# A change to a kernel

A Trainium2 kernel in Tile for eight cores. Each change is traced through the code before it is run; then its result is given, and at the end why.

## The inputs

From the reference program:

~~~python
D_MODEL = 2048
BATCH = 1
SEQ = 512
DEPTH = 1
CTX_LEN = 256
GRID_W = 64
N_MIXERS = 2
N_HEADS = 16
HEAD_DIM = D_MODEL // N_HEADS
WIN_ROWS = 8
WIN_COLS = 16
Q_COLS = 16
K_COLS = Q_COLS + WIN_COLS
POOL_WINDOWS = (2, 4, 8, 16)
N_POOL_GROUPS = len(POOL_WINDOWS)
POOL_GROUP = D_MODEL // N_POOL_GROUPS
D_FF = -(-8 * D_MODEL // (3 * 256)) * 256
N_ADA = 6
LN_EPS = 1e-5
DN_ALPHA = (2 * DEPTH) ** 0.25
DN_BETA = (8 * DEPTH) ** -0.25
N_NA_LAYERS = len([i for i in range(DEPTH) if i % N_MIXERS == 0])
N_POOL_LAYERS = DEPTH - N_NA_LAYERS
kernel_name = "hybrid_natten_pool_deepnorm_dit"
_drawn_inputs = setup_float32
def setup_float32(seed: int = 0) -> dict:
    key = jax.random.key(0)
    ks = jax.random.split(key, 20)
    f32 = jnp.float32
    def nrm(k, shape, s):
        return jax.random.normal(k, shape, f32) * s
    v_scale = jnp.concatenate([jnp.ones((2 * D_MODEL,), f32), jnp.full((D_MODEL,), DN_BETA, f32)])
    return {
        "x": nrm(ks[0], (BATCH, SEQ, D_MODEL), 1.0),
        "c": nrm(ks[1], (BATCH, D_MODEL), 1.0),
        "ctx": nrm(ks[2], (BATCH, CTX_LEN, D_MODEL), 1.0),
        "c_ctx": nrm(ks[3], (D_MODEL,), 1.0),
        "ada_w": nrm(ks[4], (DEPTH, D_MODEL, N_ADA * D_MODEL), 0.5 * D_MODEL ** -0.5),
        "ada_b": nrm(ks[5], (DEPTH, N_ADA * D_MODEL), 0.02),
        "ln_mix_g": 1.0 + nrm(ks[6], (DEPTH, D_MODEL), 0.02),
        "ln_mix_b": nrm(ks[7], (DEPTH, D_MODEL), 0.02),
        "ln_ffn_g": 1.0 + nrm(ks[8], (DEPTH, D_MODEL), 0.02),
        "ln_ffn_b": nrm(ks[9], (DEPTH, D_MODEL), 0.02),
        "na_w_qkv": nrm(ks[10], (N_NA_LAYERS, D_MODEL, 3 * D_MODEL), D_MODEL ** -0.5) * v_scale,
        "na_w_o": nrm(ks[11], (N_NA_LAYERS, D_MODEL, D_MODEL), DN_BETA * D_MODEL ** -0.5),
        "na_rpb": nrm(ks[12], (N_NA_LAYERS, N_HEADS, 2 * WIN_ROWS - 1, 2 * WIN_COLS - 1), 0.1),
        "pool_w": nrm(ks[13], (N_POOL_LAYERS, N_POOL_GROUPS, POOL_GROUP, POOL_GROUP), DN_BETA * POOL_GROUP ** -0.5),
        "pool_scale": 1.0 + nrm(ks[14], (N_POOL_LAYERS, D_MODEL), 0.05),
        "ffn_w_in": nrm(ks[15], (DEPTH, D_MODEL, 2 * D_FF), D_MODEL ** -0.5),
        "ffn_w_out": nrm(ks[16], (DEPTH, D_FF, D_MODEL), DN_BETA * D_FF ** -0.5),
    }
def setup_float32(seed=0):
    import zlib
    import numpy as np
    out = dict(_drawn_inputs(seed))
    spreads = {}
    factors = {'ctx': 7.255,
     'c_ctx': 3.069,
     'ada_b': 6.55,
     'ln_mix_g': 2.779,
     'ln_mix_b': 2.808,
     'ln_ffn_g': 23.764,
     'ln_ffn_b': 22.959,
     'na_rpb': 200.0}
    for name, (base, spread) in spreads.items():
        noise = np.random.default_rng([zlib.crc32(name.encode()), seed]).standard_normal(out[name].shape)
        drawn = base * np.exp(spread * noise) if base else spread * noise
        out[name] = __import__('jax').numpy.asarray(drawn.astype(out[name].dtype))
    for name, factor in factors.items():
        out[name] = (out[name] * factor).astype(out[name].dtype)
    return out
def setup_inputs():
    return {k: jnp.asarray(v).astype(jnp.bfloat16) for k, v in setup_float32(0).items()}
~~~

## The kernel

This version passes the check below.

~~~python
from contextlib import ExitStack
import concourse.bass as bass
from concourse import mybir
AXES = ("core_a", "core_b", "hbm")
GROUPS = [list(range(8))]
BF = mybir.dt.bfloat16
F32 = mybir.dt.float32
ACTF = mybir.ActivationFunctionType
ALU = mybir.AluOpType
ENG = mybir.EngineType
AX = mybir.AxisListType
ALPHA = 2.0 ** 0.25
EPS = 1e-5
NEG = -1e30
D = 2048
KT = 16
FF = 704
NWARM = 3
def input_shard_spec():
    return {
        "ctx": (None, None, AXES),
        "na_rpb": (None, AXES, None, None),
        "na_w_o": (None, None, AXES),
        "ffn_w_out": (None, AXES, None),
    }
def kernel(tc, ins, outs):
    nc = tc.nc
    out = outs[0]
    with ExitStack() as st:
        pp = st.enter_context(tc.sbuf_pool(name="persist", bufs=1))
        ps = st.enter_context(tc.psum_pool(name="psum", bufs=1))
        dp = st.enter_context(tc.tile_pool(name="dram", bufs=1, space=bass.MemoryType.DRAM))
        est = ExitStack()
        ep = est.enter_context(tc.sbuf_pool(name="early", bufs=1))
        def bank(shape, dt=F32, name="bk"):
            return ps.tile(shape, dt, tag="b", bufs=6, name=name)
        def abank(shape, dt=F32, name="ab"):
            return ps.tile(shape, dt, tag="a", bufs=2, name=name)
        st.enter_context(tc.manual_schedule(engines={ENG.PE, ENG.SP, ENG.Activation, ENG.DVE}))
        pid = nc.sync.partition_id()
        trig = []
        def behind(ins_, op, reason, cls=mybir.DependencyClass.NoSync):
            tc.add_manual_dep(ins_, op.ins.name, mybir.DependencyInfo(cls, mybir.DependencyReason.DATA), reason=reason)
        def xchg(dst, src, stream, after=None, **kw):
            with tc.collective(replica_groups=GROUPS, shared_outs=[dst], sems=1, stream=stream) as cc_:
                if after is not None:
                    behind(cc_.barrier_signals[0], after, "ready signal behind an urgent send")
                (recv,) = cc_.sems
                inc = cc_.remote_dma_broadcast_einops(dst, src, remote_sem=recv, **kw)
                trig.append(cc_.last_trigger)
                cc_.wait_inc(recv, inc, acquire=[dst])
        onesf = pp.tile([128, 128], F32, name="onesf")
        ident = pp.tile([128, 128], BF, name="ident")
        rep16 = pp.tile([16, 128], BF, name="rep16")
        blkq = pp.tile([128, 128], F32, name="blkq")
        ones_row = pp.tile([1, 128], BF, name="ones_row")
        epsc = pp.tile([128, 2], F32, name="epsc")
        neghalf = pp.tile([128, 1], F32, name="neghalf")
        pad = pp.tile([16, 2, 64], BF, name="pad")
        rpb = pp.tile([16, 2, 31], BF, name="rpb")
        mk16 = pp.tile([16, 3, 32], BF, name="mk16")
        c_sb = pp.tile([128, 2, 16], BF, name="c_sb")
        cs = ep.tile([128, 2, 256], BF, name="cs")
        nc.scalar.dma_start(out=cs[:], in_=ins["ctx"][0].rearrange("(t p) d -> p t d", p=128))
        nc.scalar.dma_start(out=c_sb[:, 0, :], in_=ins["c"][0].rearrange("(p t) -> p t", t=16))
        nc.scalar.dma_start(out=c_sb[:, 1, :], in_=ins["c_ctx"].rearrange("(p t) -> p t", t=16))
        nc.gpsimd.memset(rpb[:], 0.0)
        nc.gpsimd.memset(pad[:], 0.0)
        nc.gpsimd.memset(ones_row[:], 1.0)
        nc.gpsimd.memset(onesf[:], 1.0)
        nc.gpsimd.affine_select(out=ident[:], in_=onesf[:], pattern=[[1, 128]], compare_op=ALU.is_equal,
                                fill=0.0, base=0, channel_multiplier=-1)
        nc.gpsimd.affine_select(out=rep16[:], in_=onesf[0:16, :], pattern=[[0, 8], [1, 16]], compare_op=ALU.is_equal,
                                fill=0.0, base=0, channel_multiplier=-1)
        nc.gpsimd.memset(blkq[:], 1.0 / D)
        nc.gpsimd.affine_select(out=blkq[:], in_=blkq[:], pattern=[[-8, 16], [0, 8]], compare_op=ALU.is_ge,
                                fill=0.0, base=0, channel_multiplier=1)
        nc.gpsimd.affine_select(out=blkq[:], in_=blkq[:], pattern=[[8, 16], [0, 8]], compare_op=ALU.is_ge,
                                fill=0.0, base=7, channel_multiplier=-1)
        nc.gpsimd.memset(neghalf[:], -0.5)
        nc.gpsimd.memset(epsc[:, 0:1], 0.0)
        nc.gpsimd.memset(epsc[:, 1:2], EPS)
        nc.gpsimd.memset(mk16[:], 0.0)
        for s, j in ((0, 0), (1, 1), (2, 3)):
            m = mk16[:, s, :]
            if j == 1:
                nc.gpsimd.affine_select(out=m, in_=m, pattern=[[1, 32]], compare_op=ALU.is_ge, fill=NEG,
                                        base=0, channel_multiplier=-1)
                nc.gpsimd.affine_select(out=m, in_=m, pattern=[[-1, 32]], compare_op=ALU.is_ge, fill=NEG,
                                        base=15, channel_multiplier=1)
            elif j == 0:
                nc.gpsimd.affine_select(out=m, in_=m, pattern=[[1, 32]], compare_op=ALU.is_ge, fill=NEG,
                                        base=8, channel_multiplier=-1)
                nc.gpsimd.affine_select(out=m[:, 16:32], in_=m[:, 16:32], pattern=[[-1, 16]], compare_op=ALU.is_ge,
                                        fill=NEG, base=7 - 16, channel_multiplier=1)
            else:
                nc.gpsimd.affine_select(out=m[:, 0:16], in_=m[:, 0:16], pattern=[[1, 16]], compare_op=ALU.is_ge,
                                        fill=NEG, base=-8, channel_multiplier=-1)
                nc.gpsimd.affine_select(out=m, in_=m, pattern=[[-1, 32]], compare_op=ALU.is_ge, fill=NEG,
                                        base=23, channel_multiplier=1)
        nc.scalar.dma_start(out=rpb[1:16], in_=ins["na_rpb"][0].rearrange("h d x -> d h x"))
        nc.gpsimd.tensor_copy(pad[:, :, 17:48], rpb[:, :, ::-1])
        adaw = ins["ada_w"][0].rearrange("(p t) (s c) -> p t s c", t=16, s=6)
        adab = ins["ada_b"].rearrange("o (s c) -> o s c", s=6)
        cols = bass.ds(pid * 256, 256)
        ada1 = []
        def load_ada1(i):
            for s in range(2):
                t = ep.tile([128, 4, 256], BF, tag="ada", bufs=12, name="ada1")
                if i < 3:
                    nc.sync.dma_start(out=t[:], in_=adaw[:, 4 * i:4 * i + 4, s, cols])
                ada1.append(t)
            if i == 3:
                for u in range(2):
                    for s in range(2):
                        nc.sync.dma_start(out=ada1[6 + s][:, 2 * u:2 * u + 2],
                                          in_=adaw[:, 12 + 2 * u:14 + 2 * u, s, cols])
        xs = ep.tile([128, 4, 256], BF, name="xs")
        abrow = pp.tile([1, 2, 256], BF, name="abrow")
        accz = pp.tile([128, 4, 256], BF, name="accz")
        nc.gpsimd.memset(accz[:], 0.0)
        load_ada1(0)
        nc.sync.dma_start(out=xs[:], in_=ins["x"][0].rearrange("(t p) d -> p t d", p=128)[:, :, cols])
        load_ada1(1)
        load_ada1(2)
        nc.sync.dma_start(out=abrow[:], in_=adab[:, 0:2, cols])
        load_ada1(3)
        wq_d = ins["na_w_qkv"][0].rearrange("(k p) (s c) -> k p s c", p=128, s=3)
        wqkv = ep.tile([128, KT, 3, 256], BF, name="wqkv")
        KORD = [2 * R + i for i in range(2) for R in range(8)]
        wload = [nc.sync.dma_start(out=wqkv[:, kt], in_=wq_d[kt, :, :, cols]) for kt in KORD[:10]]
        scr = dp.tile([2, 16, 64], BF, name="scr")
        th = pp.tile([128, 2, 16], F32, name="th")
        nc.scalar.activation(th[:], c_sb[:], ACTF.Tanh, scale=0.5)
        nc.scalar.dma_start(out=scr[:].rearrange("h d x -> d h x"), in_=pad[:])
        bt = pp.tile([128, 2, 512], BF, name="bt")
        sap = scr[:]
        for h in range(2):
            nc.sync.dma_start(out=bt[:, h], in_=bass.AP(sap.tensor, sap.offset + 1024 * h + 49,
                                                        [[64, 8], [1, 16], [1, 512]]))
        for kt in KORD[10:]:
            nc.sync.dma_start(out=wqkv[:, kt], in_=wq_d[kt, :, :, cols])
        sc = pp.tile([128, 16, 2], BF, name="sc")
        s1 = pp.tile([128, 2, 16], F32, name="s1")
        nc.vector.scalar_tensor_tensor(s1[:], th[:], 1.0, c_sb[:], ALU.add, ALU.mult)
        nc.vector.tensor_scalar(sc[:].rearrange("p t v -> p v t"), s1[:], 0.5, None, ALU.mult)
        scf = pp.tile([128, 16], F32, name="scf")
        nc.vector.tensor_scalar(scf[:], s1[:, 0], 0.5, None, ALU.mult)
        onesb = pp.tile([128, 128], BF, name="onesb")
        nc.gpsimd.memset(onesb[:], 1.0)
        scz = pp.tile([128, 16, 32], BF, name="scz")
        nc.gpsimd.memset(scz[:], 0.0)
        nc.vector.tensor_copy(scz[:, :, 0:1], sc[:, :, 0:1])
        pm = abank([128, 2, 2, 2], name="pm")
        pts = [bank([128, 768], BF, name=f"pt{i}") for i in range(2)]
        first = True
        for t in range(16):
            for s in range(2):
                for i in range(2):
                    nc.tensor.matmul(pm[:, s, i], ada1[2 * (t // 4) + s][:, t % 4, i * 128:(i + 1) * 128], sc[:, t, :],
                                     start=first, stop=False, skip_group_check=True)
                    first = False
            if t == 7:
                for i in range(2):
                    for q in range(4):
                        nc.tensor.transpose(pts[i][:, q * 128:(q + 1) * 128], xs[:, q, i * 128:(i + 1) * 128],
                                            ident[:])
        for s in range(2):
            for i in range(2):
                nc.tensor.matmul(pm[:, s, i], abrow[:, s, i * 128:(i + 1) * 128], ones_row[:, 0:2],
                                 start=False, stop=True, skip_group_check=True)
        hx = [ep.tile([128, 8, 512], BF, name=f"hx{i}") for i in range(2)]
        hxcb = pp.tile([128, 2, 2048], BF, tag="hxc", bufs=1, name="hxcb")
        hxc = [hxcb[:, i].rearrange("p (R c) -> p R c", R=8) for i in range(2)]
        hm = [ep.tile([128, 512], BF, name=f"hm{i}") for i in range(2)]
        hc = [ep.tile([128, 256], BF, name=f"hc{i}") for i in range(2)]
        def x_copy(i, half):
            ho = hm[i][:].rearrange("p (o r c) -> p r o c", o=8, r=8)
            pi = pts[i][:, 0:512].rearrange("p (r o c) -> p r o c", r=8, o=8)
            o = slice(4 * half, 4 * half + 4)
            (nc.scalar.copy if half else nc.vector.tensor_copy)(ho[:, :, o], pi[:, :, o])
        def x_send(i):
            x_copy(i, 0)
            x_copy(i, 1)
            xchg(hx[i][:], hm[i][:], "j2" if i else "j0", repeat="R p f -> S p R f")
        x_copy(0, 0)
        x_copy(0, 1)
        xchg(hx[0][:, :, 0:256], hm[0][:, 0:256], "j0", repeat="R p f -> S p R f")
        mods = pp.tile([128, 8], F32, name="mods")
        mod = pp.tile([128, 8, 8], F32, name="mod")
        nc.scalar.copy(mods[:, 0:4], pm[:, 0].rearrange("p i v -> p (i v)"))
        mop = nc.vector.tensor_scalar(mods[:, 4:8], pm[:, 1].rearrange("p i v -> p (i v)"), 1.0, None, ALU.add)
        tc.add_manual_dep(wload[2].ins, mop.ins.name,
                          mybir.DependencyInfo(mybir.DependencyClass.Sync, mybir.DependencyReason.DATA),
                          reason="weights behind the parameter gather")
        xchg(mod[:], mods[:], "j2", repeat="R p f -> S p R f")
        xchg(hx[0][:, :, 256:512], hm[0][:, 256:512], "j3", repeat="R p f -> S p R f")
        behind(trig[-1].ins, trig[-2], "second token half behind the parameter gather")
        for i in range(2):
            for q in range(2):
                nc.tensor.transpose(pts[i][:, 512 + q * 128:640 + q * 128], cs[:, q, i * 128:(i + 1) * 128], ident[:])
        def warm(n, rhs=None):
            pw = abank([128, 512], name="pw")
            rhs = wo[:, 0:2].rearrange("p t f -> p (t f)") if rhs is None else rhs
            for _ in range(n):
                nc.tensor.matmul(pw[:], ident[:], rhs, start=True, stop=True)
        pmk = abank([128, 96], name="pmk")
        nc.tensor.matmul(pmk[:], rep16[:], mk16[:].rearrange("c s k -> c (s k)"), start=True, stop=True)
        mk = pp.tile([128, 3, 32], BF, name="mk")
        nc.vector.tensor_copy(mk[:].rearrange("p s k -> p (s k)"), pmk[:])
        warm(NWARM, xs[:, 0:2].rearrange("p t f -> p (t f)"))
        def c_send(i):
            (nc.scalar.copy if i else nc.vector.tensor_copy)(hc[i][:], pts[i][:, 512:768])
            xchg(hxc[i], hc[i][:], "j3" if i else "j1", repeat="R p f -> S p R f")
        lnb = pp.tile([128, 4, 256], BF, name="lnb")
        ada2 = []
        for t in range(16):
            a = ep.tile([128, 4, 256], BF, tag="ada", bufs=12, name="ada2")
            nc.sync.dma_start(out=a[:, 0:3], in_=adaw[:, t, 2:5, cols])
            ada2.append(a)
            if t == 3:
                nc.sync.dma_start(out=accz[0:1], in_=adab[:, 2:6, cols])
            if t == 7:
                for i, n in enumerate(("ln_mix_g", "ln_mix_b", "ln_ffn_g", "ln_ffn_b")):
                    src = ins[n][0]
                    nc.sync.dma_start(out=lnb[:, i], in_=bass.AP(src.tensor, src.offset, [[0, 16], [256, 8], [1, 256]]))
        wo = pp.tile([128, KT, 256], BF, name="wo")
        for i in range(8):
            nc.sync.dma_start(out=wo[:, 2 * i:2 * i + 2],
                              in_=ins["na_w_o"][0].rearrange("(k p) c -> p k c", p=128)[:, 2 * i:2 * i + 2])
        xres = pp.tile([128, 4, 256], BF, name="xres")
        nc.sync.dma_start(out=xres[:], in_=ins["x"][0][bass.ds(pid * 64, 64), :].rearrange(
            "(j a) (q f) -> (a q) j f", j=4, q=8))
        win = pp.tile([128, KT, 2 * FF], BF, name="win")
        win_d = ins["ffn_w_in"][0].rearrange("(k p) (s c) -> k p s c", p=128, s=2)
        win_p = win_d.rearrange("k p s c -> p k s c")
        winl, gates = [], []
        for u in range(2):
            kt = 0
            while kt < KT:
                w = 2 if (u == 0 and kt < 12) or (u == 1 and kt >= 8) else 1
                k2 = slice(kt, kt + w)
                if u == 0 and kt in (4, 8):
                    gates.append(len(winl))
                winl.append(nc.sync.dma_start(out=win[:, k2, 352 * u:352 * u + 352],
                                              in_=win_p[:, k2, 0, bass.ds(pid * FF + 352 * u, 352)]))
                nc.sync.dma_start(out=win[:, k2, FF + 64 + 320 * u:FF + 384 + 320 * u],
                                  in_=win_p[:, k2, 1, bass.ds(pid * FF + 320 * u, 320)])
                kt += w
        for kt in range(0, KT, 4):
            nc.sync.dma_start(out=win[:, kt:kt + 4, FF:FF + 64], in_=win_d.rearrange("k p s c -> p k s c")[
                :, kt:kt + 4, 1, bass.ds(pid * FF + 640, 64)])
        pk = [bank([128, 512], name=f"pk{h}") for h in range(2)]
        pv = [bank([128, 2, 256], name=f"pv{g}") for g in range(2)]
        pkc = pvc = None
        def mods_of(kt, v):
            R, a = kt // 2, 2 * (kt % 2) + v
            return mod[:, R, a:a + 1], mod[:, R, 4 + a:5 + a]
        biast = pp.tile([128, 2, 3, 4, 64], BF, name="biast")
        def bias_tiles(after):
            OFF = (0, -8, -16)
            for h in range(2):
                btv = bt[:, h].rearrange("p (r x) -> p r x", x=64)
                for s in range(3):
                    for (slot, ok, n) in (((0, 0, 4),) if s != 1 else ((0, 3, 1), (1, 0, 3))):
                        x0 = 16 + OFF[s] + 8 * ok
                        for u in range(n):
                            op = nc.gpsimd.tensor_tensor(
                                out=biast[:, h, s, slot + u].rearrange("p (r c) -> p r c", c=8),
                                in0=btv[:, :, 63 - x0 - 8 * u:55 - x0 - 8 * u:-1],
                                in1=mk[:, s, 8 * (ok + u):8 * (ok + u) + 8].unsqueeze(1).to_broadcast([128, 8, 8]),
                                op=ALU.add)
                            for a_ in after:
                                tc.add_manual_dep(op.ins, a_.ins.name,
                                                  mybir.DependencyInfo(mybir.DependencyClass.NoSync,
                                                                       mybir.DependencyReason.DATA),
                                                  reason="bias tiles behind the gathers")
        NDV = 8
        acc = ep.tile([128, 768], F32, name="acc")
        accb = ep.tile([128, 768], BF, name="accb")
        def ada2_dve(t):
            w = ada2[t][:, 0:3].rearrange("p s c -> p (s c)")
            prev = acc[:] if t else accz[:, 0:3].rearrange("p s c -> p (s c)")
            nc.vector.scalar_tensor_tensor(acc[:], w, scf[:, t:t + 1], prev, ALU.mult, ALU.add)
        lna = pp.tile([128, 2, 256], F32, name="lna")
        kT = pp.tile([128, 2, 512], BF, name="kT")
        kcT = pp.tile([128, 2, 256], BF, name="kcT")
        V = pp.tile([128, 4, 256], BF, name="V")
        Vm = pp.tile([128, 2, 256], BF, name="Vm")
        Vc = pp.tile([128, 2, 256], BF, name="Vc")
        def k_main(n_, c0=0, c1=512):
            kt = KORD[n_]
            for h in range(2):
                nc.tensor.matmul(pk[h][:, c0:c1], wqkv[:, kt, 1, h * 128:(h + 1) * 128], hx[kt % 2][:, kt // 2, c0:c1],
                                 start=n_ == c0 == 0, stop=n_ == KT - 1, skip_group_check=True)
        def v_main(n_, gs=range(4)):
            kt = KORD[n_]
            for g in gs:
                nc.tensor.matmul(pv[g // 2][:, g % 2], hx[kt % 2][:, kt // 2, g * 128:(g + 1) * 128], wqkv[:, kt, 2],
                                 start=n_ == 0 and g % 2 == 0, stop=n_ == KT - 1, skip_group_check=True)
        def k_ctx(n_):
            kt = KORD[n_]
            for h in range(2):
                nc.tensor.matmul(pkc[:, h], wqkv[:, kt, 1, h * 128:(h + 1) * 128], hxc[kt % 2][:, kt // 2],
                                 start=n_ == 0 and h == 0, stop=n_ == KT - 1, skip_group_check=True)
        def v_ctx(n_):
            kt = KORD[n_]
            for g in range(2):
                nc.tensor.matmul(pvc[:, g], hxc[kt % 2][:, kt // 2, g * 128:(g + 1) * 128], wqkv[:, kt, 2],
                                 start=n_ == 0 and g == 0, stop=n_ == KT - 1, skip_group_check=True)
        def mod_x(n_, c0=0, c1=512):
            hx_k = hx[n_ // 8][:, n_ % 8, c0:c1]
            sh_, sc_ = mods_of(KORD[n_], 0)
            nc.vector.tensor_scalar(hx_k, hx_k, sc_, sh_, ALU.mult, ALU.add)
        def mod_c(n_):
            hc_k = hxc[n_ // 8][:, n_ % 8]
            sh_, sc_ = mods_of(KORD[n_], 1)
            nc.scalar.activation(hc_k, hc_k, ACTF.Identity, scale=sc_, bias=sh_)
        H0, H1 = range(8), range(8, 16)
        for n_ in H0:
            if n_ == 0:
                for c0 in (0, 256):
                    for m_ in (0, 1):
                        mod_x(m_, c0, c0 + 256)
                        k_main(m_, c0, c0 + 256)
                        v_main(m_, (c0 // 128, c0 // 128 + 1))
            elif n_ > 1:
                mod_x(n_)
                k_main(n_)
                v_main(n_)
            if n_ == 2:
                c_send(0)
            elif n_ == 3:
                x_send(1)
            elif n_ == 5:
                c_send(1)
                del pts[:]
                bias_tiles(trig[-2:])
        pkc = bank([128, 2, 256], name="pkc")
        pvc = bank([128, 2, 256], name="pvc")
        for n_ in H0:
            mod_c(n_)
            k_ctx(n_)
            v_ctx(n_)
        for n_ in H1:
            mod_x(n_)
        for n_ in H1:
            mod_c(n_)
        for t in range(5):
            ada2_dve(t)
        for n_ in H1:
            k_main(n_)
        for n_ in H1:
            k_ctx(n_)
        nc.scalar.copy(kT[:, 0], pk[0][:])
        nc.scalar.copy(kT[:, 1], pk[1][:])
        nc.scalar.copy(kcT[:], pkc[:])
        def v_done(g):
            (nc.vector.tensor_copy if g else nc.scalar.copy)(V[:, 2 * g:2 * g + 2], pv[g][:])
        def vm_copies():
            nc.gpsimd.tensor_copy(Vm[0:64, 0], V[0:64, 2])
            nc.gpsimd.tensor_copy(Vm[64:128, 0], V[64:128, 0])
            nc.gpsimd.tensor_copy(Vm[0:64, 1], V[0:64, 3])
            nc.gpsimd.tensor_copy(Vm[64:128, 1], V[64:128, 1])
        nc.scalar.mul(lna[:], lnb[:, 0:2], ALPHA)
        qT = pp.tile([128, 2, 512], BF, name="qT")
        SCL = 128.0 ** -0.5
        pqs = {}
        def q_unit(hf, h, u):
            if u == 0:
                pqs[hf, h] = (bank if hf else abank)([128, 256], name="pq")
            pq = pqs[hf, h]
            for n_ in range(4 * u, 4 * u + 4):
                kt = KORD[n_]
                nc.tensor.matmul(pq[:], wqkv[:, kt, 0, h * 128:(h + 1) * 128],
                                 hx[kt % 2][:, kt // 2, hf * 256:(hf + 1) * 256], start=n_ == 0, stop=n_ == KT - 1)
            if u == 3 and not hf:
                q_ev(hf, h)
        def q_ev(hf, h):
            pq = pqs.pop((hf, h))
            for jj in range(2):
                j = 2 * hf + jj
                qo = qT[:, h, j * 128:(j + 1) * 128].rearrange("p (r o c) -> p o r c", r=8, o=2)
                qi = pq[:, jj * 128:(jj + 1) * 128].rearrange("p (o r c) -> p o r c", r=8, o=2)
                nc.scalar.mul(qo, qi[:, :, ::-1], SCL)
        def q_head(hf, h):
            for u in range(4):
                q_unit(hf, h, u)
        oTs = [pp.tile([128, 2, 128], BF, name=f"oTs{j}") for j in range(4)]
        ST = {}
        def bias_of(j, h):
            return biast[:, h, (0, 1, 1, 2)[j]].rearrange("p o x -> p (o x)")
        def att_s(j, h, post=True, bk=None):
            s = (bk or bank)([128, 512], name="sc_ps")
            qv = qT[:, h, j * 128:(j + 1) * 128]
            ko = kT[:, h].rearrange("p (o x) -> p o x", o=8)
            nc.tensor.matmul(s[:, 256:512], qv, kcT[:, h], start=True, stop=True)
            if j in (0, 3):
                o0 = 0 if j == 0 else 4
                nc.tensor.matmul(s[:, 0:256], qv, ko[:, o0:o0 + 4], start=True, stop=j > 1)
            else:
                o0 = 1 if j == 1 else 3
                nc.tensor.matmul(s[:, 0:64], qv, ko[:, o0 + 3], start=True, stop=False)
                nc.tensor.matmul(s[:, 64:256], qv, ko[:, o0:o0 + 3], start=False, stop=j > 1)
            if j < 2:
                nc.tensor.matmul(s[:, 0:256], ident[:], bias_of(j, h), start=False, stop=True)
            ST[j, h] = s
            if post:
                att_p(j, h)
        def att_p(j, h):
            s = ST[j, h]
            if j > 1:
                nc.vector.tensor_tensor(out=s[:, 0:256], in0=s[:, 0:256], in1=bias_of(j, h), op=ALU.add)
            nm = pp.tile([128, 1], F32, tag="nm", bufs=4, name="nm")
            nc.vector.tensor_reduce(nm[:], s[:], AX.X, ALU.max, negate=True)
            P = pp.tile([128, 512], BF, tag="P", bufs=4, name="P")
            rs = pp.tile([128, 1], F32, tag="rs", bufs=4, name="rs")
            nc.scalar.activation(P[:], s[:], ACTF.Exp, bias=nm[:], accum_out=rs[:])
            ST[j, h] = (P, rs)
        def att_n(j, h):
            P, rs = ST[j, h]
            ri = pp.tile([128, 1], F32, tag="ri", bufs=4, name="ri")
            nc.vector.reciprocal(ri[:], rs[:])
            nc.vector.tensor_scalar(P[:], P[:], ri[:], None, ALU.mult)
        def att_t(j, h, dve=False):
            P, rs = ST[j, h]
            pt = bank([128, 512], BF, name="ptp")
            for t in range(4):
                nc.tensor.transpose(pt[:, t * 128:(t + 1) * 128], P[:, t * 128:(t + 1) * 128], ident[:])
            PT = pp.tile([128, 512], BF, tag="PT", bufs=2, name="PT")
            (nc.vector.tensor_copy if dve else nc.scalar.copy)(PT[:], pt[:])
            ST[j, h] = PT
        def att_o(j, h):
            PT = ST.pop((j, h))
            hs = slice(h * 128, (h + 1) * 128)
            tl = [(V[:, 0, hs], V[:, 1, hs]), (Vm[:, 0, hs], V[:, 1, hs]), (Vm[:, 1, hs], V[:, 2, hs]),
                  (V[:, 2, hs], V[:, 3, hs])][j]
            po = bank([128, 128], name="po")
            vs = [tl[0], tl[1], Vc[:, 0, hs], Vc[:, 1, hs]]
            for t in range(4):
                nc.tensor.matmul(po[:], vs[t], PT[:, t * 128:(t + 1) * 128], start=t == 0, stop=t == 3)
            op = nc.vector.tensor_copy(oTs[j][:, h].rearrange("p (r x) -> p r x", r=8),
                                       po[:].rearrange("p (r x) -> p r x", r=8)[:, ::-1])
            if h == 1 and j == 0:
                behind(winl[gates[0]].ins, op, "weights behind the attention exchange", mybir.DependencyClass.Sync)
        psm = [None, None]
        def ada2_cols(i):
            w = (512, 256)[i]
            psm[i] = abank([128, w], name=f"a2c{i}")
            for t0 in (8, 12):
                for g in range(4):
                    wt = ada2[t0 + g][:, 0:3].rearrange("p s c -> p (s c)")[:, 512 * i:512 * i + w]
                    nc.tensor.matmul(psm[i][32 * g:32 * g + 32], scz[:, t0 + g], wt, start=t0 == 8, stop=t0 == 12)
        def ada2_sum(i):
            w = (512, 256)[i]
            nc.vector.tensor_tensor(accb[:, 512 * i:512 * i + w], psm[i][:], acc[:, 512 * i:512 * i + w], ALU.add)
        def ada2_end(i):
            w = (512, 256)[i]
            psm[i] = abank([128, w], name=f"a2{i}")
            nc.tensor.matmul(psm[i][:], onesb[:], accb[:, 512 * i:512 * i + w], start=True, stop=True)
        def g2_make():
            pc = abank([128, 256], name="g2c")
            for t0 in range(0, 16, 4):
                for g in range(4):
                    nc.tensor.matmul(pc[32 * g:32 * g + 32], scz[:, t0 + g], adag[:, t0 + g], start=t0 == 0,
                                     stop=t0 == 12)
            ag = lp.tile([128, 256], BF, name="ag")
            nc.vector.tensor_tensor(ag[:], pc[:], accz[:, 3], ALU.add)
            return ag
        def g2_end(ag):
            p2 = abank([128, 256], name="g2p")
            nc.tensor.matmul(p2[:], onesb[:], ag[:], start=True, stop=True)
            nc.scalar.copy(g2s[:], p2[:])
            g2_send()
        a2r = pp.tile([128, 2, 256], F32, name="a2r")
        g1r = pp.tile([128, 256], F32, name="g1r")
        g2r = pp.tile([128, 8, 256], BF, name="g2r")
        A2 = pp.tile([128, 256], F32, name="A2")
        B2 = pp.tile([128, 256], F32, name="B2")
        g2s = pp.tile([128, 256], BF, name="g2s")
        def g2_send():
            xchg(g2r[:], g2s[:], "j0", trig_h2, repeat="R p f -> S p R f")
        a2s = pp.tile([16, 2, 256], F32, name="a2s")
        def ada2_ev():
            nc.vector.tensor_copy(a2s[:, 0], psm[0][0:16, 256:512])
            nc.vector.tensor_scalar(a2s[:, 1], psm[1][0:16, 0:256], 1.0, None, ALU.add)
        def ada2_send():
            xchg(a2r[:], a2s[:], "j2", repeat="R a s f -> S (a R) s f")
        def ln_mods(i):
            if i == 0:
                nc.vector.tensor_tensor(A2[:], lnb[:, 0], a2r[:, 1], ALU.mult)
                nc.vector.tensor_tensor(B2[:], lnb[:, 1], a2r[:, 1], ALU.mult)
            else:
                nc.vector.tensor_tensor(B2[:], B2[:], a2r[:, 0], ALU.add)
        oTr, ysd = {}, {}
        yrec = [pp.tile([128, 2, 256], BF, name=f"yr{i}") for i in range(2)]
        def gather_o(j):
            oTr[j] = pp.tile([128, 8, 256], BF, tag="oTr", bufs=2, name="oTr")
            xchg(oTr[j][:], oTs[j][:].rearrange("p h t -> p (h t)"), f"j{j}", trig_h2 if j > 1 else None,
                 repeat="R p f -> S p R f")
        pys = {}
        YST = ("j3", "j0", "j2", "j3")
        HST = ("j1", "j2", "j2", "j3")
        def wo_mm(j, k0=0, k1=KT):
            py = pys.get(j) or bank([128, 256], name="py")
            for k in range(k0, k1):
                nc.tensor.matmul(py[:], oTr[j][:, k // 2, (k % 2) * 128:(k % 2 + 1) * 128], wo[:, k], start=k == 0,
                                 stop=k == KT - 1)
            pys[j] = py
        def wo_ev(j):
            py = pys.pop(j)
            ysd[j] = pp.tile([128, 256], BF, tag="ysd", bufs=2, name="ysd")
            op = nc.vector.tensor_tensor(ysd[j][:], py[:], g1r[:], ALU.mult)
            if j == 0:
                behind(winl[gates[1]].ins, op, "weights behind the first partial sums", mybir.DependencyClass.Sync)
            xchg(yrec[j // 2][:, j % 2], ysd[j][:], YST[j], trig_h2 if j > 1 else None, rearrange="R (S a) f -> S (a R) f")
        A = [(0, 0), (0, 1), (1, 0), (1, 1)]
        B = [(2, 0), (2, 1), (3, 0), (3, 1)]
        q_head(0, 0)
        q_head(0, 1)
        for jh in A:
            att_s(*jh, post=False, bk=abank if jh == A[3] else None)
        for jh in A[:3]:
            att_p(*jh)
        att_n(*A[0])
        att_p(*A[3])
        att_n(*A[1])
        for n_ in H1:
            v_main(n_, (0, 1))
        v_done(0)
        for n_ in range(8, 12):
            v_ctx(n_)
        ada2_dve(5)
        att_t(*A[0])
        att_n(*A[2])
        att_n(*A[3])
        for n_ in range(12, 16):
            v_ctx(n_)
        nc.scalar.copy(Vc[:], pvc[:])
        att_t(*A[1], dve=True)
        for n_ in range(8, 10):
            v_main(n_, (2, 3))
        att_o(*A[0])
        att_o(*A[1])
        gather_o(0)
        ada2_dve(6)
        ada2_dve(7)
        for n_ in range(10, 16):
            v_main(n_, (2, 3))
        v_done(1)
        vm_copies()
        att_t(*A[2])
        ada2_cols(0)
        ada2_sum(0)
        att_t(*A[3])
        ada2_cols(1)
        ada2_sum(1)
        att_o(*A[2])
        att_o(*A[3])
        gather_o(1)
        ada2_end(0)
        ada2_end(1)
        nc.scalar.copy(g1r[:], psm[0][:, 0:256])
        ada2_ev()
        wo_mm(0)
        wo_ev(0)
        ada2_send()
        q_unit(1, 0, 0)
        LN = {}
        def ln_in(key, y_ap, res, alpha, part=0, parts=1, sq_dve=False):
            if part == 0:
                stt = pp.tile([128, parts, 2], F32, tag=f"lns{parts}", bufs=2, name="lns")
                t = pp.tile([128, 256], F32, tag="lnt", bufs=2, name="lnt")
                LN[key] = (t, stt)
            t, stt = LN[key]
            w = 256 // parts
            cs_ = slice(part * w, (part + 1) * w)
            sq = pp.tile([128, w], BF, tag=f"lnq{w}", bufs=1, name="lnq")
            nc.vector.scalar_tensor_tensor(t[:, cs_], res[:, cs_], alpha, y_ap, ALU.mult, ALU.add,
                                           accum_out=stt[:, part, 0:1])
            if sq_dve:
                nc.vector.scalar_tensor_tensor(sq[:], t[:, cs_], 1.0, t[:, cs_], ALU.mult, ALU.mult,
                                               accum_out=stt[:, part, 1:2])
            else:
                nc.scalar.activation(sq[:], t[:, cs_], ACTF.Square, accum_out=stt[:, part, 1:2])
        def ln_stat(key):
            t, stt = LN[key]
            parts = stt.shape[1]
            pst = abank([128, 2], name="pst")
            for i in range(parts):
                nc.tensor.matmul(pst[:], blkq[:], stt[:, i], start=i == 0, stop=i == parts - 1)
            mv = pp.tile([128, 2], F32, tag="lnm", bufs=2, name="lnm")
            nc.vector.scalar_tensor_tensor(mv[:], pst[:], 1.0, epsc[:], ALU.mult, ALU.add)
            ve = pp.tile([128, 1], F32, tag="lnve", bufs=2, name="lnve")
            nc.vector.scalar_tensor_tensor(ve[:], mv[:, 0:1], mv[:, 0:1], mv[:, 1:2], ALU.mult, ALU.subtract,
                                           reverse1=True)
            rstd = pp.tile([128, 1], F32, tag="lnr", bufs=2, name="lnr")
            nc.gpsimd.tensor_tensor(out=rstd[:], in0=ve[:], in1=neghalf[:], op=ALU.pow)
            LN[key] = (t, mv, rstd)
        def ln_u(key, g):
            t, mv, rstd = LN[key]
            u = pp.tile([128, 256], F32, tag="lnu", bufs=2, name="lnu")
            nc.vector.scalar_tensor_tensor(u[:], t[:], mv[:, 0:1], g, ALU.subtract, ALU.mult)
            return u
        def ln_out(key, dst, g, b, u=None):
            rstd = LN[key][2]
            u = ln_u(key, g) if u is None else u
            return nc.vector.scalar_tensor_tensor(dst, u[:], rstd[:], b, ALU.mult, ALU.add)
        h2b = {}
        h2r = [pp.tile([128, 2, 8, 2, 8, 16], BF, tag="hxc", bufs=1, name="h2r0"), None]
        def ln1_a(j):
            hf, jj = j // 2, j % 2
            ln_in(("m", j), yrec[hf][:, jj], xres[:, j], ALPHA, sq_dve=j == 0)
        def ln1_b(j):
            ln_stat(("m", j))
        us = {}
        def ln1_u(j):
            us[j] = ln_u(("m", j), A2[:])
        def ln1_c(j):
            h2b[j] = pp.tile([128, 1, 256], BF, tag="h2b", bufs=2, name="h2b")
            ln_out(("m", j), h2b[j][:, 0], A2[:], B2[:], us.pop(j, None))
        def ln1_d(j):
            hf, jj = j // 2, j % 2
            pt = abank([128, 2, 128], BF, name="pth")
            for i in range(2):
                nc.tensor.transpose(pt[:, i], h2b[j][:, 0, i * 128:(i + 1) * 128], ident[:])
            hs = pp.tile([128, 2, 8, 16], BF, tag="hs", bufs=2, name="hs")
            nc.scalar.copy(hs[:].rearrange("p i q a -> p i a q"), pt[:].rearrange("p i (a q) -> p i a q", q=8))
            xchg(h2r[hf][:, jj].rearrange("p R i q a -> p R (i q a)"), hs[:].rearrange("p i q a -> p (i q a)"),
                 HST[j], trig_h2 if j > 1 else trig[-1], repeat="R p f -> S p R f")
        def ln1_e(j):
            hf, jj = j // 2, j % 2
            ln_out(("m", j), x1a[hf][:, jj], lna[:, 0], lna[:, 1])
        ln1_a(0)
        ln_mods(0)
        wo_mm(1)
        ln1_b(0)
        ln1_u(0)
        wo_ev(1)
        ln_mods(1)
        q_unit(1, 0, 1)
        q_unit(1, 0, 2)
        q_unit(1, 0, 3)
        q_ev(1, 0)
        q_unit(1, 1, 0)
        ln1_c(0)
        ln1_d(0)
        q_unit(1, 1, 1)
        ln1_a(1)
        q_unit(1, 1, 2)
        q_unit(1, 1, 3)
        ln1_b(1)
        ln1_u(1)
        ln1_c(1)
        q_ev(1, 1)
        est.close()
        for k in (0, 2, 1, 3):
            att_s(*B[k], post=False)
        lp = st.enter_context(tc.sbuf_pool(name="late", bufs=1, reuse_waits="tile"))
        wout = lp.tile([128, 5, D], BF, name="wout")
        wout5 = lp.tile([128, D // 2], BF, name="wout5")
        adag = lp.tile([128, 16, 256], BF, name="adag")
        for t0 in range(0, 16, 4):
            nc.sync.dma_start(out=adag[:, t0:t0 + 4], in_=adaw[:, t0:t0 + 4, 5, cols])
        wout_d = ins["ffn_w_out"][0]
        for m in range(5):
            for s in range(4):
                nc.sync.dma_start(out=wout[:, m, s * 512:(s + 1) * 512],
                                  in_=wout_d[m * 128:m * 128 + 128, s * 512:(s + 1) * 512])
        for s in range(2):
            nc.sync.dma_start(out=wout5[64 * s:64 * s + 64, :], in_=wout_d[640:FF, 1024 * s:1024 * s + 1024])
        x1a = [lp.tile([128, 2, 256], F32, name=f"x1{i}") for i in range(2)]
        h2r[1] = lp.tile([128, 2, 8, 2, 8, 16], BF, name="h2r1")
        aT = [lp.tile([128, 6, 2, 8, 16], BF, name=f"aT{i}") for i in range(2)]
        pgs = {}
        def ffn_mm(hf, m, t0, tn, ss=range(2)):
            if (hf, m) not in pgs:
                pgs[hf, m] = bank([128, 2, 256], name="pg")
            pg = pgs[hf, m]
            for s in ss if m < 5 else (0,):
                c0 = ((0, FF + 64)[s] + m * 128) if m < 5 else 640
                for kt in range(KT):
                    nc.tensor.matmul(pg[:, s, 128 * t0:128 * (t0 + tn)], win[:, kt, c0:c0 + 128],
                                     h2r[hf][:, t0:t0 + tn, :, kt % 2, kt // 2], start=kt == 0, stop=kt == KT - 1)
        def ffn_act(hf, m):
            pg = pgs.pop((hf, m))
            sg = lp.tile([128, 256], F32, tag="sg", bufs=2, name="sg")
            r0 = 0 if m < 5 else 64
            nc.scalar.activation(sg[r0:128], pg[0:128 - r0, 0], ACTF.Silu)
            for h in (slice(0, 128),) if m < 5 else (slice(64, 128), slice(0, 64)):
                nc.vector.tensor_tensor(aT[hf][h, m].rearrange("p j R a -> p (j R a)"), sg[r0:128],
                                        pg[:, 1] if m < 5 else pg[64:128, 0], ALU.mult)
        def ffn_in(hf, m):
            ffn_mm(hf, m, 0, 2)
            ffn_act(hf, m)
        y2r, fins = {}, {}
        pos_ = []
        def half_tile(hf, jj, pos, rhs, qs=None):
            for i in range(2):
                r = slice(64 * i, 64 * i + 64)
                if pos[i] is not None:
                    nc.tensor.matmul(pos[i], aT[hf][r, 5, jj].rearrange("p R a -> p (R a)"),
                                     rhs[r, qs[i]] if qs else rhs[r], start=True, stop=False)
        def full_tiles(hf, jj, po, rhs):
            for m in range(5):
                nc.tensor.matmul(po, aT[hf][:, m, jj].rearrange("p R a -> p (R a)"), rhs(m), start=False, stop=m == 4)
        def ffn_out(j, half):
            hf, jj = j // 2, j % 2
            if half == 0:
                y2s[j] = lp.tile([128, 8, 256], BF, tag="y2", bufs=2, name="y2")
            y2 = y2s[j]
            if half == 0:
                pos_[:] = [[bank([128, 512], name="po2") for _ in range(2)] for _ in range(2)]
                for k in range(2):
                    half_tile(hf, jj, [p[:] for p in pos_[k]], wout5[:, 512 * k:512 * k + 512])
            pos = pos_[half]
            for i in range(2):
                c0 = 1024 * i + 512 * half
                full_tiles(hf, jj, pos[i][:], lambda m: wout[:, m, c0:c0 + 512])
                nc.vector.tensor_tensor(y2[:].rearrange("p q f -> p (q f)")[:, c0:c0 + 512], pos[i][:],
                                        g2r[:].rearrange("p q f -> p (q f)")[:, c0:c0 + 512], ALU.mult)
            if half:
                y2r[j] = lp.tile([128, 8, 256], BF, tag="rc", bufs=2, name="rc")
                xchg(y2r[j][:], y2[:], f"j{j}", trig_h2, rearrange="R (S a) q f -> S (a q) R f")
        def ffn_out_c(j, fh, qg):
            hf, jj = j // 2, j % 2
            if fh == qg == 0:
                y2s[j] = lp.tile([128, 2, 8, 128], BF, tag="y2", bufs=2, name="y2")
                y2r[j] = lp.tile([128, 2, 8, 128], BF, tag="rc", bufs=2, name="rc")
                w5 = wout5[:].rearrange("p (q f) -> p q f", q=4)
                del pos_[:]
                for k in range(2):
                    f5 = slice(128 * k, 128 * k + 128)
                    pos_.append([bank([128, 4, 128], name="po2") for _ in range(2)])
                    if (j, k) == (3, 1):
                        pos_[1][1:] = [(pos_[1][1][:, 0:2], bank([128, 2, 128], name="po2")[:])]
                        half_tile(hf, jj, [pos_[1][0][:], pos_[1][1][0]], w5[:, :, f5], (slice(0, 4), slice(0, 2)))
                        half_tile(hf, jj, [None, pos_[1][1][1]], w5[:, :, f5], (None, slice(2, 4)))
                    else:
                        half_tile(hf, jj, [p[:] for p in pos_[k]], w5[:, :, f5])
            fs = slice(128 * fh, 128 * fh + 128)
            po = pos_[fh][qg]
            for i, p in enumerate(po if isinstance(po, tuple) else (po[:],)):
                w = p.shape[1]
                q_ = slice(4 * qg + i * w, 4 * qg + i * w + w)
                full_tiles(hf, jj, p, lambda m: wout[:, m].rearrange("p (q f) -> p q f", q=8)[:, q_, fs])
                nc.vector.tensor_tensor(y2s[j][:, fh, q_], p, g2r[:, q_, fs], ALU.mult)
            if qg:
                xchg(y2r[j][:, fh], y2s[j][:, fh], RS[j, fh], rearrange="R (S a) q f -> S (a q) R f")
        y2s = {}
        RS = {(2, 0): "j3", (2, 1): "j2", (3, 0): "j1", (3, 1): "j3"}
        oview = out[0].rearrange("(R j a) (q f) -> j (a q) R f", R=8, j=4, q=8)
        def fin_a(j):
            hf, jj = j // 2, j % 2
            pr = lp.tile([128, 256], F32, tag="prs", bufs=1, name="prs")
            nc.vector.tensor_reduce(pr[:], y2r[j][:].rearrange("p R f -> p f R"), AX.X, ALU.add)
            ln_in(("f", j), pr[:], x1a[hf][:, jj], 1.0)
        def fin_c(j, fh, on_pe):
            hf, jj = j // 2, j % 2
            if on_pe:
                pr = bank([128, 128], name="pr")
                for R in range(8):
                    nc.tensor.matmul(pr[:], ident[:], y2r[j][:, fh, R], start=R == 0, stop=R == 7)
            else:
                pr = lp.tile([128, 128], F32, tag="prs", bufs=1, name="prc")
                nc.vector.tensor_reduce(pr[:], y2r[j][:, fh].rearrange("p R f -> p f R"), AX.X, ALU.add)
            ln_in(("f", j), pr[:], x1a[hf][:, jj], 1.0, fh, 2, on_pe)
        def fin_b(j, streams, stat=True):
            if stat:
                ln_stat(("f", j))
            ob = lp.tile([128, 256], BF, tag="ob", bufs=2, name="ob")
            obop = ln_out(("f", j), ob[:], lnb[:, 2], lnb[:, 3])
            fin = lp.tile([128, 8, 256], BF, tag="fin", bufs=2, name="fin")
            n = 128 // len(streams)
            fins[j] = [obop]
            for i, st_ in enumerate(streams):
                xchg(fin[i * n:i * n + n], ob[i * n:i * n + n], st_, repeat="R p f -> S p R f")
                if j < 2:
                    fins[j].append(nc.sync.dma_start(out=oview[j], in_=fin[:]))
            if j >= 2:
                for i in range(2):
                    fins[j].append(nc.sync.dma_start(out=oview[j][64 * i:64 * i + 64], in_=fin[64 * i:64 * i + 64]))
        ffn_mm(0, 0, 0, 1, (0,))
        ln1_d(1)
        trig_h2 = trig[-1]
        att_p(*B[0])
        att_p(*B[1])
        att_n(*B[0])
        att_p(*B[2])
        att_n(*B[1])
        att_p(*B[3])
        att_n(*B[2])
        ffn_mm(0, 0, 0, 1, (1,))
        ffn_mm(0, 1, 0, 1)
        att_n(*B[3])
        ffn_mm(0, 0, 1, 1)
        ffn_act(0, 0)
        att_t(*B[0])
        att_t(*B[1])
        ffn_mm(0, 1, 1, 1)
        ffn_act(0, 1)
        att_o(*B[0])
        att_o(*B[1])
        gather_o(2)
        att_t(*B[2])
        att_t(*B[3])
        ffn_in(0, 2)
        att_o(*B[2])
        att_o(*B[3])
        gather_o(3)
        ln1_e(0)
        ln1_e(1)
        ffn_in(0, 3)
        for j in (2, 3):
            wo_mm(j)
            wo_ev(j)
        ln1_a(2)
        ag = g2_make()
        ffn_in(0, 5)
        ln1_b(2)
        ln1_c(2)
        ln1_a(3)
        g2_end(ag)
        ffn_in(0, 4)
        ffn_out(0, 0)
        ln1_d(2)
        ln1_b(3)
        ln1_c(3)
        ffn_out(0, 1)
        ln1_d(3)
        ln1_e(2)
        ln1_e(3)
        ffn_out(1, 0)
        ffn_out(1, 1)
        ffn_in(1, 0)
        ffn_in(1, 1)
        fin_a(0)
        ffn_in(1, 2)
        fin_b(0, ("j0",))
        fin_a(1)
        ffn_in(1, 3)
        ffn_in(1, 5)
        fin_b(1, ("j1",))
        ffn_in(1, 4)
        for fh in range(2):
            for qg in range(2):
                ffn_out_c(2, fh, qg)
        fin_c(2, 0, False)
        ffn_out_c(3, 0, 0)
        pr21 = lp.tile([128, 128], F32, tag="prs2", bufs=1, name="pr21")
        def red21(i):
            c = slice(64 * i, 64 * i + 64)
            nc.vector.tensor_reduce(pr21[:, c], y2r[2][:, 1, :, c].rearrange("p R f -> p f R"), AX.X, ALU.add)
        red21(0)
        ffn_out_c(3, 0, 1)
        red21(1)
        ln_in(("f", 2), pr21[:], x1a[1][:, 0], 1.0, 1, 2)
        ffn_out_c(3, 1, 0)
        ffn_out_c(3, 1, 1)
        ln_stat(("f", 2))
        fin_b(2, ("j0", "j2"), False)
        fin_c(3, 0, True)
        fin_c(3, 1, True)
        fin_b(3, ("j1", "j3"))
        behind(fins[2][2].ins, fins[3][0], "store behind the last gather", mybir.DependencyClass.Sync)
~~~

## The check

Each version is built for the chip and then run in the instruction-level simulator with its race detector on. The run must end, and the outputs must be finite and agree with the reference within bounds. A version can fail by a data race, a semaphore race, a deadlock, NaN or inf, wrong values, a read of memory that it has not written, or a refusal by the build. The simulator fills memory that was never written with NaN and refuses most reads of bytes that still belong to an earlier tile. Tile gives a tile its slot at its first write; tiles of one tag take their slots in the order in which the code first writes them, while other ready work may be reordered; a deadlock over slots is found when the kernel is built.

## Change 1, to the kernel above

~~~diff
--- before.py
+++ after.py
@@ -54,7 +54,8 @@
         rep16 = pp.tile([16, 128], BF, name="rep16")
         blkq = pp.tile([128, 128], F32, name="blkq")
         ones_row = pp.tile([1, 128], BF, name="ones_row")
-        epsc = pp.tile([128, 2], F32, name="epsc")
+        epsc = pp.tile([128, 3], F32, name="epsc")
+        epsk = pp.tile([128, 3], F32, name="epsk")
         neghalf = pp.tile([128, 1], F32, name="neghalf")
         pad = pp.tile([16, 2, 64], BF, name="pad")
         rpb = pp.tile([16, 2, 31], BF, name="rpb")
@@ -78,7 +79,9 @@
         nc.gpsimd.affine_select(out=blkq[:], in_=blkq[:], pattern=[[8, 16], [0, 8]], compare_op=ALU.is_ge,
                                 fill=0.0, base=7, channel_multiplier=-1)
         nc.gpsimd.memset(neghalf[:], -0.5)
-        nc.gpsimd.memset(epsc[:, 0:1], 0.0)
+        nc.gpsimd.memset(epsc[:], 0.0)
+        nc.gpsimd.memset(epsk[:], 0.0)
+        nc.gpsimd.memset(epsk[:, 1:2], 256.0 * EPS)
         nc.gpsimd.memset(epsc[:, 1:2], EPS)
         nc.gpsimd.memset(mk16[:], 0.0)
         for s, j in ((0, 0), (1, 1), (2, 3)):
@@ -537,13 +540,13 @@
         for n_ in range(12, 16):
             v_ctx(n_)
         nc.scalar.copy(Vc[:], pvc[:])
+        ada2_dve(6)
         att_t(*A[1], dve=True)
         for n_ in range(8, 10):
             v_main(n_, (2, 3))
         att_o(*A[0])
         att_o(*A[1])
         gather_o(0)
-        ada2_dve(6)
         ada2_dve(7)
         for n_ in range(10, 16):
             v_main(n_, (2, 3))
@@ -569,16 +572,18 @@
         LN = {}
         def ln_in(key, y_ap, res, alpha, part=0, parts=1, sq_dve=False):
             if part == 0:
-                stt = pp.tile([128, parts, 2], F32, tag=f"lns{parts}", bufs=2, name="lns")
+                stt = pp.tile([128, parts, 3], F32, tag=f"lns{parts}", bufs=2, name="lns")
                 t = pp.tile([128, 256], F32, tag="lnt", bufs=2, name="lnt")
                 LN[key] = (t, stt)
-            t, stt = LN[key]
+            t, stt = LN[key][0:2]
             w = 256 // parts
             cs_ = slice(part * w, (part + 1) * w)
             sq = pp.tile([128, w], BF, tag=f"lnq{w}", bufs=1, name="lnq")
             nc.vector.scalar_tensor_tensor(t[:, cs_], res[:, cs_], alpha, y_ap, ALU.mult, ALU.add,
                                            accum_out=stt[:, part, 0:1])
             if sq_dve:
+                if parts == 2:
+                    nc.scalar.mul(stt[:, part, 2:3], stt[:, part, 0:1], -1.0)
                 nc.vector.scalar_tensor_tensor(sq[:], t[:, cs_], 1.0, t[:, cs_], ALU.mult, ALU.mult,
                                                accum_out=stt[:, part, 1:2])
             else:
@@ -588,15 +593,30 @@
             parts = stt.shape[1]
             pst = abank([128, 2], name="pst")
             for i in range(parts):
-                nc.tensor.matmul(pst[:], blkq[:], stt[:, i], start=i == 0, stop=i == parts - 1)
+                nc.tensor.matmul(pst[:], blkq[:], stt[:, i, 0:2], start=i == 0, stop=i == parts - 1)
             mv = pp.tile([128, 2], F32, tag="lnm", bufs=2, name="lnm")
-            nc.vector.scalar_tensor_tensor(mv[:], pst[:], 1.0, epsc[:], ALU.mult, ALU.add)
+            nc.vector.scalar_tensor_tensor(mv[:], pst[:], 1.0, epsc[:, 0:2], ALU.mult, ALU.add)
             ve = pp.tile([128, 1], F32, tag="lnve", bufs=2, name="lnve")
             nc.vector.scalar_tensor_tensor(ve[:], mv[:, 0:1], mv[:, 0:1], mv[:, 1:2], ALU.mult, ALU.subtract,
                                            reverse1=True)
             rstd = pp.tile([128, 1], F32, tag="lnr", bufs=2, name="lnr")
             nc.gpsimd.tensor_tensor(out=rstd[:], in0=ve[:], in1=neghalf[:], op=ALU.pow)
             LN[key] = (t, mv, rstd)
+        def ln_stat_fast(key, part):
+            t, stt = LN[key][0:2]
+            if part == 0:
+                LN[key] = (t, stt, abank([128, 3], name="pst"))
+            pst = LN[key][2]
+            if part == 0:
+                nc.tensor.matmul(pst[:], blkq[:], epsk[:], start=True, stop=False)
+            nc.tensor.matmul(pst[:], blkq[:], stt[:, part], start=False, stop=part == 1)
+            if part == 1:
+                ve = pp.tile([128, 1], F32, tag="lnve", bufs=2, name="lnve")
+                nc.vector.tensor_scalar(out=ve[:], in0=pst[:, 0:1], scalar1=pst[:, 2:3], scalar2=pst[:, 1:2],
+                                        op0=ALU.mult, op1=ALU.add)
+                rstd = pp.tile([128, 1], F32, tag="lnr", bufs=2, name="lnr")
+                nc.gpsimd.tensor_tensor(out=rstd[:], in0=ve[:], in1=neghalf[:], op=ALU.pow)
+                LN[key] = (t, pst, rstd)
         def ln_u(key, g):
             t, mv, rstd = LN[key]
             u = pp.tile([128, 256], F32, tag="lnu", bufs=2, name="lnu")
@@ -860,6 +880,8 @@
         ln_stat(("f", 2))
         fin_b(2, ("j0", "j2"), False)
         fin_c(3, 0, True)
+        ln_stat_fast(("f", 3), 0)
         fin_c(3, 1, True)
-        fin_b(3, ("j1", "j3"))
+        ln_stat_fast(("f", 3), 1)
+        fin_b(3, ("j1", "j3"), False)
         behind(fins[2][2].ins, fins[3][0], "store behind the last gather", mybir.DependencyClass.Sync)
~~~

### Trace

1. The diff in order:
   - `epsc` grows from [128, 2] to [128, 3] and a new persistent tile `epsk` [128, 3] F32 appears.
   - The Pool memsets now clear all of both tiles, then set `epsk[:, 1:2]` to 256·EPS and `epsc[:, 1:2]` to EPS.
   - `ada2_dve(6)` moves ahead of `att_t(*A[1], dve=True)`.
   - `ln_in`: `stt` becomes [128, parts, 3] (tags lns1, lns2), the unpack takes `[0:2]`, and an ACT `mul` writes column 2 when `sq_dve and parts == 2`.
   - `ln_stat` slices `0:2` of `stt` and of `epsc`.
   - New `ln_stat_fast` uses one PSUM tile of tag "a", and tags lnve and lnr.
   - The tail calls it for ("f", 3), and `fin_b(3, ..., False)` skips `ln_stat`.

2. Constants. Does a partial overwrite on Pool leave a wrong value? `memset(epsc[:], 0.0)` precedes `memset(epsc[:, 1:2], EPS)`, and the two overlap, so Tile records the write-after-write. `epsk` has the same shape. Each Q7 core writes its own 16 partitions in both instructions. All three columns of `epsk` are written before any matmul reads them: [0, 256·EPS, 0].

3. Does the epsilon come out at the right size? The two selects leave `blkq` as 8×8 diagonal blocks of 1/2048. The matmul `blkq.T @ epsk` gives, in column 1, 8 · 256·EPS / 2048 = EPS. Columns 0 and 2 give 0. That equals what `epsc` added in `ln_stat`.

4. Space. Main persistent items: win 45056, wo 8192, hxcb 8192, oTr 8192, P and PT 6144, g2r 4096, and the remaining named tiles bring pp to about 127.7 thousand bytes, plus about 0.8 thousand of small padded tiles. The late pool is 78848: wout 20480, wout5 2048, adag 8192, x1 4096, h2r1 8192, aT 6144, sg 2048, y2 8192, rc 8192, prs 1024, prs2 512, ob 1024, fin 8192, ag 512. The early pool is smaller, at about 76.3 thousand. The sum is near 207300 against about 212,800 (about 208 KiB), so about 5.4 KiB is free. The growth is `epsk` plus at most a few bytes per `stt`, tens of bytes in all. It fits.

5. `ada2_dve(6)`. Is the accumulator order kept, and can the DVE wait for ever? Calls run 0..4, 5, 6, then 7, each writing `acc` and each after the first also reading it, so the sum is unchanged. Nothing between the old and new place touches `acc`. The call needs `ada2[6]`. Tag "ada" has 12 slots: `ada1` takes 8, `ada2[0..3]` take 4, and `ada2[6]` is the 15th tile, reusing `ada1[2]`. The readers of `ada1[2]` are the early `pm` matmuls. On SP the load for t=6 stands before the load for t=12, the first that needs a slot freed by `ada2_dve(0)`. The SP gate `gates[0]`, which waits for `att_o(0, 1)`, stands on `winl`, later in the SP queue than all `ada2` loads. So DVE may be delayed here, but it waits on nothing that waits on it.

6. Next neighbours on DVE: the PT copy of `att_t(*A[1], dve=True)` now follows `ada2_dve(6)`. PE's `att_o(*A[1])` waits for that copy; none of `ada2_dve(6)`'s inputs comes from that `att_o`. No cycle.

7. `ln_in` for old users. ("m", j) has parts 1: ("m", 0) has `sq_dve=True`, but `parts == 2` is false, so there is no `mul`. ("f", 0) and ("f", 1) have parts 1 and `sq_dve` False. ("f", 2) has parts 2 and `sq_dve` False in both halves, so its column 2 stays unwritten. Is that NaN read? `ln_stat` reads `stt[:, i, 0:2]`, which excludes it. `parts = stt.shape[1]` is still the part count. Matmul output [128, 2] and `epsc[:, 0:2]` agree in shape.

8. `ln_in` for ("f", 3). `fin_c(3, 0, True)` passes fh=0, parts 2, `on_pe` True. DVE writes `t[:, 0:128]` with `accum_out=stt[:, 0, 0:1]`; ACT reads that column and writes `stt[:, 0, 2:3]` = −sum; DVE writes `stt[:, 0, 1:2]`. Is the accumulator result ordered before the ACT read? It is a tracked read-after-write in one tile, and Tile generates the semaphore. Columns 1 and 2 are disjoint bytes. Part 1 repeats this with `stt[:, 1]`. All three columns of both parts are written before `blkq` × `stt[:, part]`.

9. The tuple lengths. After part 0, `LN[key] = (t, stt, pst)`. `ln_in` for part 1 takes `LN[key][0:2]`, so unpacking works. After part 1 it is `(t, pst, rstd)`, which `ln_u` unpacks as `t, mv, rstd`, and `ln_out` takes `[2]`. `ln_stat` never sees the ("f", 3) entry because `fin_b` gets `stat=False`.

10. The PSUM group. Matmuls: `epsk` start=True, stop=False; `stt[:, 0]` start=False; `stt[:, 1]` start=False, stop=True. Could another start clear the bits in between? Between parts, `fin_c(3, 1, True)` takes `pr` from tag "b", another bank. No other `abank` is made there. On the PSUM page of the Trainium skill, a start clears only its own 2 KiB bank, so the sum over three matmuls stands. All matmuls cover the same 128 partitions and 3 columns.

11. Tag "a" slots. The last users are pst of ("f", 1), ("f", 2) and then ("f", 3). The last needs the slot two back, pst of ("f", 1), whose reader is the `mv` op of `fin_b(1)`, earlier on DVE. No later `abank` asks for a slot while this one is held through `ln_u`.

12. Can PE stall in a ring? PE's part-0 matmul waits for ACT's `mul` and DVE's squares, which wait for `pr` of half 0, which waits for the (3, 0) exchange. The (3, 1) exchange was issued by `ffn_out_c(3, 1, 1)` before all this. ACT's `mul` has nothing before it that waits on this PE matmul. The chain is linear.

13. Operand legality. `tensor_scalar(out=ve, in0=pst[:, 0:1], scalar1=pst[:, 2:3], scalar2=pst[:, 1:2])` draws three operands from PSUM. Is that refused or read as zero? The PSUM page limits VectorE to one PSUM tensor input and says that pointer scalars do not count; here the tensor is `in0` alone. Both scalars are F32, so they share one dtype, as the VectorE page demands of two pointers in one instruction. `ln_u` has `t` and `g` in SBUF and only the scalar `pst[:, 0:1]` in PSUM. Pool reads `ve` and `neghalf`, both SBUF, never `pst`.

14. Bank collision: DVE reads `pst` only after the last matmul into it, a tracked dependency, and no later matmul writes that bank.

15. Value: ve = mean·(−mean) + (E[t²] + EPS), the same variance as `mean·mean` subtracted in reverse by `ln_stat`. Then pow −0.5 as before. Only fp32 rounding differs.

16. Weighing. No fault was found. The riskiest new access is the DVE `tensor_scalar` with two PSUM scalars beside a PSUM input; the pointer-scalar exemption closes it, and `stop=part == 1` with the tracked read closes its ordering. The forecast is that the version should pass, with a small remainder for unseen builder rules.

Verdict before the run: it passes the check (chance of passing: 90 in 100).

### Result

The version passed the check.

## Why change 1 passed

A near version deadlocked:

~~~text
concourse.bass_interp.DeadlockException: Deadlock detected!
Tile pth_1099 (needed by I-1100, InstMatmult from kernel.py::626) is waiting for a slot of tag 'a' of pool 'psum' (bufs=2); all of that tag's slots are held by pst_1017, pst_954.
If the tiles on a line above must be live at the same time, raise bufs= for their tag or give some of them another tag.
~~~

From that version to this one (the hunks that bear on the fault; 4 others are left out):

~~~diff
--- before.py
+++ after.py
@@ -588,8 +593,8 @@
             parts = stt.shape[1]
             pst = abank([128, 2], name="pst")
-            nc.tensor.matmul(pst[:], blkq[:], epsc[:], start=True, stop=False)
             for i in range(parts):
-                nc.tensor.matmul(pst[:], blkq[:], stt[:, i], start=False, stop=i == parts - 1)
-            mv = pst
+                nc.tensor.matmul(pst[:], blkq[:], stt[:, i, 0:2], start=i == 0, stop=i == parts - 1)
+            mv = pp.tile([128, 2], F32, tag="lnm", bufs=2, name="lnm")
+            nc.vector.scalar_tensor_tensor(mv[:], pst[:], 1.0, epsc[:, 0:2], ALU.mult, ALU.add)
             ve = pp.tile([128, 1], F32, tag="lnve", bufs=2, name="lnve")
             nc.vector.scalar_tensor_tensor(ve[:], mv[:, 0:1], mv[:, 0:1], mv[:, 1:2], ALU.mult, ALU.subtract,
@@ -598,4 +603,19 @@
             nc.gpsimd.tensor_tensor(out=rstd[:], in0=ve[:], in1=neghalf[:], op=ALU.pow)
             LN[key] = (t, mv, rstd)
+        def ln_stat_fast(key, part):
+            t, stt = LN[key][0:2]
+            if part == 0:
+                LN[key] = (t, stt, abank([128, 3], name="pst"))
+            pst = LN[key][2]
+            if part == 0:
+                nc.tensor.matmul(pst[:], blkq[:], epsk[:], start=True, stop=False)
+            nc.tensor.matmul(pst[:], blkq[:], stt[:, part], start=False, stop=part == 1)
+            if part == 1:
+                ve = pp.tile([128, 1], F32, tag="lnve", bufs=2, name="lnve")
+                nc.vector.tensor_scalar(out=ve[:], in0=pst[:, 0:1], scalar1=pst[:, 2:3], scalar2=pst[:, 1:2],
+                                        op0=ALU.mult, op1=ALU.add)
+                rstd = pp.tile([128, 1], F32, tag="lnr", bufs=2, name="lnr")
+                nc.gpsimd.tensor_tensor(out=rstd[:], in0=ve[:], in1=neghalf[:], op=ALU.pow)
+                LN[key] = (t, pst, rstd)
         def ln_u(key, g):
             t, mv, rstd = LN[key]
@@ -861,5 +881,7 @@
         fin_b(2, ("j0", "j2"), False)
         fin_c(3, 0, True)
+        ln_stat_fast(("f", 3), 0)
         fin_c(3, 1, True)
-        fin_b(3, ("j1", "j3"))
+        ln_stat_fast(("f", 3), 1)
+        fin_b(3, ("j1", "j3"), False)
         behind(fins[2][2].ins, fins[3][0], "store behind the last gather", mybir.DependencyClass.Sync)
~~~

The place most easily broken is how long a `pst` tile keeps one of the two slots of tag "a".

In the near version `ln_stat` set `mv = pst`, so every later reader of `mv` held that PSUM tile. `ln1_e(j)` calls `ln_out` without a ready `u`, so it runs `ln_u` again and reads `mv[:, 0:1]`. `ln1_e(0)` and `ln1_e(1)` are written after `ln1_d(1)`, with attention work between.

The message fits: `pst_954` and `pst_1017` are likely those of ("m", 0) and ("m", 1), and `pth_1099` is likely the tile of `ln1_d(1)`. Both slots wait for reads that `manual_schedule` keeps later on DVE, behind work that needs PE past `ln1_d(1)`, so the build finds a deadlock.

This version keeps `mv = pp.tile([128, 2], F32, tag="lnm", bufs=2, name="lnm")` and the DVE operation that fills it from `pst`. That operation is the last reader, so the slot is freed before `ln1_d(1)`.

Only `ln_stat_fast` keeps `pst` as `mv`, for ("f", 3). Its last reader is `ln_u` in `fin_b(3, ("j1", "j3"), False)`, and no tile of tag "a" is requested after it. The slot rule comes from the message and the code.

The trace in hindsight. The forecast was right. Step 11 decided it: the slot two back is that of ("f", 1), released by the `mv` operation, and no later `abank` follows ("f", 3). Recounted: 78848 bytes late, about 76.3 thousand early, about 127.7 thousand persistent, `ada2[6]` as 15th tile, t=12 as the first load needing `ada2[0]`'s slot, 8 · 256 / 2048 = 1. Step 11 did not mention that `ln1_e` rereads `mv`, the reader that makes the copy in `ln_stat` necessary. The pass settles, for the builder and simulator, the doubt over the `tensor_scalar` with two PSUM scalars; a chip run is not run.

To carry over. When a change lets a statistic be read straight from a PSUM tile instead of an SBUF copy, list every later reader of that value, helpers called again included, and check that no request for a slot of the same tag stands before the last reader while all slots are held.
